# A change to a kernel

A Trainium2 kernel in raw Bass. Each change is traced through the code before it is run; then its result is given, and at the end why.

## The inputs

From the reference program:

~~~python
D_MODEL = 2048
BATCH = 1
SEQ = 512
DEPTH = 1
MEM_LEN = 256
MIX_W = D_MODEL
LRU_W = MIX_W // 4
LRU_BLOCKS = 4
LRU_CONV = 4
LRU_C = 8.0
ML_W = 3 * MIX_W // 8
ML_HEADS = 4
ML_DH = ML_W // ML_HEADS
ML_QKV_BLOCK = 4
ML_CONV = 4
ML_CHUNK = 128
MO_W = MIX_W - LRU_W - ML_W
MO_HEADS = 6
MO_DH = MO_W // MO_HEADS
MOBA_BLOCK = 256
MOBA_TOPK = 3
MOBA_Q_CHUNK = 16
XA_HEADS = 4
XA_DH = 128
XA_W = XA_HEADS * XA_DH
RMS_EPS = 1e-6
LN_EPS = 1e-5
NEG_INF = -1e30
SPLIT_SIZES = (LRU_W, LRU_W, ML_W, ML_W, ML_W, ML_HEADS, ML_HEADS, MO_W, MO_W, MO_W, MO_W)
IN_COLS = sum(SPLIT_SIZES)
SPLIT_POINTS = tuple(int(v) for v in np.cumsum(SPLIT_SIZES)[:-1])
N_MEM = 256
EPS = 1e-6
NEG = -1e30
POOL_WINDOWS = (2, 4, 8, 16)
POOL_GROUPS = 4
POOL_GW = D_MODEL // 8
POOL_W = POOL_GROUPS * POOL_GW
SWA_CONFIGS = ((128, 1), (512, 4), (2048, 16))
SWA_GROUPS = 3
SWA_HPG = 4
SWA_HEADS = SWA_GROUPS * SWA_HPG
HEAD_DIM = 128
SWA_QKV = SWA_HEADS * HEAD_DIM
BLK = 128
GLA_HEADS = 4
def setup_inputs(seed=0):
    out = dict(first_inputs(seed))
    for name, value in second_inputs(seed + 1).items():
        if name != "x":
            out[name + "_2"] = value
    return out
def setup_inputs(seed=0):
    import zlib
    import numpy as np
    out = dict(_drawn_inputs(seed))
    spreads = {}
    factors = {'lru_ba': 8.0,
     'lru_bx': 8.0,
     'ml_conv_b': 3.846,
     'ml_bi': 8.0,
     'ml_norm_g': 5.972,
     'xa_norm_g': 8.0,
     'mem_norm_g': 8.0,
     'g_mem_2': 8.0,
     'pool_scale_2': 21.849,
     'w_alpha_2': 4.757,
     'b_alpha_2': 8.0,
     'g_gla_2': 8.0,
     'w_br_swa_2': 3.183}
    for name, (base, spread) in spreads.items():
        noise = np.random.default_rng([zlib.crc32(name.encode()), seed]).standard_normal(out[name].shape)
        drawn = base * np.exp(spread * noise) if base else spread * noise
        out[name] = jnp.asarray(drawn.astype(out[name].dtype))
    for name, factor in factors.items():
        out[name] = (out[name] * factor).astype(out[name].dtype)
    return out
~~~

## The kernel

This version passes the check below. Parts that the changes do not touch are left out, as marked.

~~~python
from contextlib import ExitStack
import concourse.bass as bass
from concourse import mybir
ALU = mybir.AluOpType
ACT = mybir.ActivationFunctionType
AX = mybir.AxisListType.X
F32 = mybir.dt.float32
F32R = mybir.dt.float32r
U32 = mybir.dt.uint32
P = 128
T = 512
NT = T // P
D = 2048
KT = D // P
M = 256
# ... lines 16 to 29 left out
GLA_HEADS, GLA_DK, GLA_DV, GLA_CHUNK = 4, 128, 256, 64
# ... lines 31 to 37 left out
PHASES = [("kv", 32, 2), ("lru", 16, 8), ("ml", 36, 18), ("moba", 48, 24), ("wout", 32, 16),
# ... lines 39 to 72 left out
        self.sem, self.names = sem, names.split()
# ... lines 74 to 76 left out
class Chain:
    def __init__(self, eng, sem):
        self.eng, self.sem, self.base, self.n = eng, sem, 0, 0
# ... lines 80 to 83 left out
    def inc(self, ins):
        ins.then_inc(self.sem, 1)
        self.n += 1
    def enter(self, i, per):
        self.before = self.base + self.n
# ... lines 89 to 92 left out
def build(nc, a, out, stop=None):
    with ExitStack() as ctx:
        base = (nc.sbuf_base + 63) // 64 * 64
        place = [base]
        def take(size):
            at = place[0]
            place[0] += (size + 63) // 64 * 64
            return at
        def at(name, shape, offset, dt=F32):
            return nc.alloc_sbuf_tensor_at(name, shape, dt, offset=offset)
        def keep(name, shape, dt=F32):
# ... lines 104 to 106 left out
            return at(name, shape, take(n), dt)
        class Region:
            def __init__(self, *stretches):
                self.stretches = [list(s) for s in stretches]
            def __call__(self, name, shape, dt=F32):
# ... lines 112 to 115 left out
                for s in self.stretches:
                    if s[0] + n <= s[1]:
                        s[0] += n
                        return at(name, shape, s[0] - n, dt)
# ... lines 120 to 123 left out
        ht_hi = at("ht_hi", [P, KT, T], ht_hi_at, F32R)
        ht_lo = at("ht_lo", [P, KT, T], ht_lo_at, F32R)
# ... lines 126 to 128 left out
        xy_at = take(KT * T * 4)
        xy = at("xy", [P, KT, T], xy_at)
        kv1_at = take(8192)
        k1, v1 = at("k1", [P, 4, M], kv1_at), at("v1", [P, 4, 2, P], kv1_at + 4096)
        kv2_at = take(8192)
        k2, v2 = at("k2", [P, 4, M], kv2_at), at("v2", [P, 4, 2, P], kv2_at + 4096)
        dist = keep("dist", [P, T])
        ident = keep("ident", [P, P])
# ... lines 137 to 150 left out
        S = [psum(f"s{i}") for i in range(4)]
        TB = [psum("t0"), psum("t1")]
        def sem(name):
            return ctx.enter_context(nc.semaphore(name))
# ... lines 155 to 171 left out
        def wait(eng, ev, name, task=0):
            eng.wait_ge(ev.sem, ev.value(name, task))
        pro = Region((m_at, m_end))
        mem_tok = pro("mem_tok", [P, 4, D])
        x_t = at("x_t", [P, KT, T], m_at)
        stack = [pro(f"stack{i}", [P, P]) for i in range(3)]
        lru_wa, lru_wx = pro("lru_wa", [P, 4, P]), pro("lru_wx", [P, 4, P])
        x_tok = at("x_tok", [P, NT, D], xy_at)
# ... lines 180 to 182 left out
        unread = at("unread", [P, D], kv1_at)
        r_diag = at("r_diag", [P, 8, P], kv2_at)
        x_n = [at(f"x_n{i}", [P, T], kv2_at + 4096 + 2048 * i) for i in range(2)]
# ... lines 186 to 190 left out
        ml = Region((m_at, m_at + 27648), (m_at + 32768, m_end))
        mb = Region((m_at + 27648, m_at + 32768))
        m_up, m_uc = ml("m_up", [P, 3 + T]), ml("m_uc", [P, T])
        m_q, m_k = ml("m_q", [P, 4, T]), ml("m_k", [P, 3, T])
# ... lines 195 to 208 stand in the diff
        a_st = mo("a_st", [P, 12])
        a_strip = mo("a_strip", [P, T])
        nrm = Region((m_at, m_end))
# ... lines 212 to 215 left out
        b_l = [nrm("b_l0", [P, 1024]), at("b_l1", [P, 1024], m_at + 8192)]
# ... lines 217 to 221 left out
        gf_row = at("gf_row", [P, D], m_at)
        lr_at = m_at + 7 * 2048
        lr_raw, lr_w = at("lr_raw", [P, KT, 16], lr_at), at("lr_w", [P, KT * 32 + 96], lr_at + 1024, F32R)
        x3u = at("x3u", [P, NT, T], lr_at + 4096 + 64)
        n_diag = at("n_diag", [P, NT, P], o_at)
        g_vt = at("g_vt", [P, NT, GLA_HEADS * GLA_DV], xy_at)
# ... lines 228 to 239 stand in the diff
        e_th, e_tmp = [mg("e_th0", [P, T]), mg("e_th1", [P, T])], mg("e_tmp", [P, T])
        yh = at("yh", [P, 8, T], m_at, F32R)
        yl = at("yl", [P, 8, T], m_at + 16384, F32R)
        y_f = at("y_f", [P, 8, T], m_at + 16384)
# ... lines 244 to 255 left out
        p_w = at("p_w", [P, 4, 2, 2, P], kv1_at)
# ... lines 257 to 265 left out
        c_l = at("c_l", [P, 1024], kv1_at)
        c_pt = at("c_pt", [P, 2, T], kv1_at + 4096)
        x3t = at("x3t", [P, NT, D], m_at)
        g_row = at("g_row", [P, D], m_at + 32768)
        y_tok = at("y_tok", [P, NT, D], xy_at)
# ... lines 271 to 282 left out
        def need(eng, s, n):
            if ready(n):
                eng.wait_ge(s, n)
# ... lines 286 to 295 left out
        in_ss, in_root, in_rec, in_diag, r_rows, r_mem_kept = [sem(f"in_{n}") for n in "ss root rec diag rows mem_kept".split()]
# ... lines 297 to 301 left out
        mlg_pe, mlg_act, mlg_dve = events("mlg_pe", "gates g"), events("mlg_act", "ln rows gc"), \
            events("mlg_dve", "rows")
        ml_pe = events("ml_pe", "qk0 v0 qk1 v1 qk2 la0 lb0 v2 o0 la1 o1 sa0 sb0 sc0 lb1 num0 o2 sa1 sb1 sc1 num1 "
                       "y0 y1 y2")
        ml_act = events("ml_act", "th0 q0 th1 vt0 q1 th2 vt1 q2 o0 f0 d0 vt2 o1 f1 d1 o2 z0 z1 root z2")
# ... lines 307 to 312 stand in the diff
        gla_yd = events("gla_yd", "y0 y1")
        lr_in, lr_hi, lr_ready, glr_done, glr_kept = [sem(n) for n in "lr_in lr_hi lr_ready glr_done glr_kept".split()]
        gv_done, gv_act, gv_dve = sem("gv_done"), sem("gv_act"), sem("gv_dve")
        gf_in, x2_t, x2_sq, x2_sq3 = [sem(n) for n in "gf_in x2_t x2_sq x2_sq3".split()]
# ... lines 317 to 326 left out
        ml_gate, ml_conv, ml_var = events("ml_gate", "rows"), sem("ml_conv"), sem("ml_var")
# ... lines 328 to 345 left out
        BANKS = [S, [proj[0], proj[1], TB[0], TB[1]]]
        VB = [[TB[0], TB[1], proj[0], proj[1]], S]
        MEM_V, MEM_K, X_BANK = [proj, S[0:2]], [TB, S[2:4]], [proj[0], proj[1], TB[0], TB[1]]
# ... lines 349 to 351 left out
        def gla_kv(c):
            bank = (S[1], S[2], S[3], TB[1])[2 * (c % 2) + c // 4]
# ... lines 354 to 364 left out
        def stack_rows(eng, s, part=slice(None)):
            rows, r = [], 0
            for name, n in STACKS[s]:
                rows.append((name, r, n))
                r += n
            for name, r, n in rows[part]:
# ... lines 371 to 374 left out
        def _(sp):
            def half(b, j, src, n=P, ks=8, off=0, s=None):
                slot = j % RING
                if s is None:
                    need(sp, lo_done, th(b, j) - RING)
# ... lines 380 to 393 left out
            def kv_rows(j):
                need(sp, lo_done, j + 1 - RING)
# ... lines 396 to 429 left out
            for pair in range(ML_PAIRS):
                for u in range(9):
                    c = (C_ML_U, C_ML_O, C_ML_Z)[u // 3] + 384 * pair + P * (u % 3)
                    unit(H4["ml"], 18 * pair + 2 * u, w1, c)
# ... lines 434 to 465 left out
            def merge_loads(name, w_branch, branch):
# ... lines 467 to 469 left out
                def body(b, i, last=False):
                    for t in range(4):
                        if t < 3 or not last:
                            gate(b, 2 + 3 * t, i * 4 + (t + 1))
                        half(b, 4 + 3 * t if t < 3 or not last else 11, w_branch[:, bass.ds((i * 4 + t + 1) * P - P, P)])
# ... lines 475 to 542 left out
        def _(pe):
            def bank_wait(b, q):
                need(pe, bank_free[q % 2], b + q // 2)
            def accumulate(b, j, dst, kts, kk, hi, lo, cols, first, last, fresh=None, done=True, step=1, part=False):
                slot = j % RING
                pe.wait_ge(lo_done, th(b, j))
                for n, kt in enumerate(kts):
# ... lines 550 to 554 left out
                    for m, (w, x) in enumerate(((wh, hi), (wh, lo), (wl, hi))):
                        ins = pe.matmul(dst, w, x[:, kt, c0:c1], start=first and n == 0 and m == 0,
                                        stop=last and n == len(kts) - 1 and m == 2)
# ... lines 558 to 572 left out
            def transposes(dst, srcs):
                for n, src in enumerate(srcs):
                    k, m = src.shape
                    ins = pe.transpose(dst[0:m, n * P:n * P + k], src, ident[0:k, 0:k])
# ... lines 577 to 580 left out
            def params(dst, stacks):
                at_col = 0
                for s in stacks:
                    n = sum(x[1] for x in STACKS[s])
                    ins = pe.transpose(dst[:, at_col:at_col + n], stack[s][0:n, :], ident[0:n, 0:n])
# ... lines 586 to 629 left out
            for n in range(WARM):
                pe.transpose(S[3][:, n % NT * P:n % NT * P + P], ident[:], ident[:])
# ... lines 632 to 681 left out
            qb = Q2["ml"]
            for pr in range(ML_PAIRS):
                def signal(ins, name):
                    assert ml_pe.names.index(name) == order[0], name
                    order[0] += 1
                    ins.then_inc(ml_pe.sem, 1)
                order = [0]
                h0, q0 = 18 * pr, 9 * pr
                def ml_unit(u, behind={}):
                    unit(H4["ml"], h0 + 2 * u, qb, q0 + u, behind=behind)
                def ml_qkv(x):
# ... lines 693 to 701 left out
                    for m, src in enumerate((m_uc[:], m_uc[:], m_up[:, 3:3 + T])):
                        ins = pe.matmul(S[m][:], m_bd[:, m, x, :], src, start=True, stop=True)
                    signal(ins, f"qk{x}")
                def ml_v(x):
# ... lines 706 to 708 left out
                    signal(transposes(TB[0], blocks(m_hf[:, x * T:(x + 1) * T])), f"v{x}")
                def ml_o(x):
# ... lines 711 to 717 left out
                    signal(transposes(TB[(1, 0, 0)[x]], blocks((m_uc, m_up, m_uc)[x][:, 3 * (x % 2):3 * (x % 2) + T])), f"o{x}")
                def ml_rows(hh):
                    h = 2 * pr + hh
                    if hh:
                        wait(pe, ml_act, "d0", pr)
# ... lines 723 to 734 stand in the diff
                    wait(pe, ml_dve, "k2", pr)
                    wait(pe, ml_act, "q2", pr)
                    for name, bank, parts in (("a", (S[0], S[2]), ((0, 0),)), ("b", (S[1], S[3]), ((1, 0), (3, 384))),
                                              ("c", (S[2], TB[1]), ((2, 0),))):
# ... lines 739 to 749 left out
                        signal(ins, f"s{name}{hh}")
                def ml_num(hh):
# ... lines 752 to 756 left out
                    signal(ins, f"num{hh}")
                def ml_y():
                    wait(pe, ml_dve, "hn", pr)
                    for x in range(3):
                        signal(transposes(S[x], [m_hr[:, c, x * P:(x + 1) * P] for c in range(NT)]), f"y{x}")
                ml_unit(0, {} if pr else {2: lambda: lru_gates(LRU_BLOCKS - 1)})
                if pr == 0:
                    wait(pe, ml_gate, "rows")
# ... lines 765 to 776 left out
                if pr == 0:
                    wait(pe, mlg_act, "rows")
                    transposes(TB[1], blocks(m_g)).then_inc(mlg_pe.sem, 1)
# ... lines 780 to 803 left out
            def probs_t(n, l, geo, ts):
                offs = [sum(g[1] for g in geo[:t]) * P for t in range(NT)]
                for t in ts:
# ... lines 807 to 809 left out
                    transposes(TB[t % 2], [l[:, offs[t] + x * P:offs[t] + (x + 1) * P] for x in range(geo[t][1])]
# ... lines 811 to 819 left out
            def v_t(y, v):
                pe.wait_ge(*y)
                transposes(TB[0], blocks(v)).then_inc(att_vt, 1)
            def tok(t):
                return lambda b: t[:, b * P:(b + 1) * P]
            def moba_head(b, qb, i, last=False):
# ... lines 826 to 833 left out
                unit(b, 6, qb, 3, behind={1: moba_scores} if last else {
                    1: moba_scores, 11: lambda: moba_probs(i, (0, 1)), 14: lambda: moba_probs(i, (2, 3))})
                if not last:
# ... lines 837 to 884 left out
            def xa_probs(h, ts):
                n = (A_XA + h) * 4
                for t in ts:
# ... lines 888 to 890 left out
                    transposes(TB[t % 2], [b_l[h % 2][:, (2 * t + blk) * P:(2 * t + blk + 1) * P] for blk in range(2)]
# ... lines 892 to 914 left out
            token_sums(Z_X1 + KT, n_acc, TB[1])
# ... lines 916 to 990 left out
            for blk in range(2):
                for t in range(NT):
                    ins = v_rows(blk, t, [KT - 2, KT - 1])
# ... lines 994 to 1001 stand in the diff
                for p2 in range(4):
                    o = (S[0], TB[0])[p2 // 2]
                    c0 = (p2 % 2) * 256
# ... lines 1005 to 1018 left out
            def gla_scores(i):
                wait(pe, gla_dve, "kk", i)
                transposes(TB[0], blocks(g_kk)).then_inc(gla_pe.sem, 1)
# ... lines 1022 to 1033 left out
            def low_rank():
                pe.wait_ge(lr_ready, 1)
                pe.wait_ge(gv_act, 2)
                narrow(TB[1][:], lr_w, 32, HT_H2).then_inc(glr_done, 1)
            for i in range(GLA_HEADS):
                last = i == GLA_HEADS - 1
# ... lines 1040 to 1043 left out
                else:
                    unit(b, 0, qb, 0, fresh=HT_H2, among=low_rank)
                    pe.wait_ge(gv_dve, 2)
                    pe.wait_ge(glr_kept, 1)
# ... lines 1048 to 1051 left out
                unit(b, 4, qb, 2, among=(lambda: gla_scores(i)) if last else None)
                if last:
# ... lines 1054 to 1058 left out
                if last:
# ... lines 1060 to 1062 left out
            def merge(name, yh0, behind=None):
# ... lines 1064 to 1068 left out
                def four(i, begun=True, last=False):
                    b, qb = i * 3 + b0, i * 4 + q0
                    for t in range(4):
                        if t < 3 or not last:
# ... lines 1073 to 1075 left out
                        if t < 3 or not last:
                            branch(b, 4 + 3 * t, qb, 2 * t + 1, proj[1])
                        else:
                            branch(b, 11, qb, 2 * t + 1, TB[0])
# ... lines 1080 to 1114 left out
            def swa_probs(i, x):
# ... lines 1116 to 1119 left out
                transposes(TB[x % 2], [w_l[:, c:c + P] for c in range(c0, c1, P)]).then_inc(swa_pe.sem, 1)
# ... lines 1121 to 1234 left out
        def _(act):
# ... lines 1236 to 1284 left out
            for kt in range(KT):
# ... lines 1286 to 1296 left out
                if 12 <= kt < 14:
                    act.wait_ge(in_rec, 1)
                    for t in range(4 * kt - 48, 4 * kt - 44):
                        act.activation(r_diag[:, t, :], ident[:], ACT.Copy, scale=r_in[:, t:t + 1]).then_inc(in_diag, 1)
# ... lines 1301 to 1374 left out
            for pr in range(ML_PAIRS):
                order = [0]
                def signal(ins, name):
                    assert ml_act.names.index(name) == order[0], name
                    order[0] += 1
                    ins.then_inc(ml_act.sem, 1)
# ... lines 1381 to 1460 left out
                if pr == 0:
                    wait(act, mlg_dve, "rows")
# ... lines 1463 to 1465 left out
                if pr == 0:
                    wait(act, mlg_pe, "g")
                    act.activation(m_gc[:], TB[1][:].rearrange("p (c n) -> p c n", n=P), ACT.Copy).then_inc(mlg_act.sem, 1)
# ... lines 1469 to 1487 left out
                signal(act.activation(m_sm[:, 24:32], m_mv[:, :, 1], ACT.Sqrt, bias=eps_ln), "root")
# ... lines 1489 to 1504 left out
            def copies(n, pt, geo):
                for t, (b0, nb) in enumerate(geo):
                    act.wait_ge(att_p, n * 4 + t + 1)
                    act.activation(pt[:, b0:b0 + nb, t * P:(t + 1) * P], TB[t % 2][:, 0:nb * P].rearrange("p (b n) -> p b n", n=P),
# ... lines 1509 to 1512 left out
            def moba_head(b, i, begun, last=False):
# ... lines 1514 to 1522 left out
                act.activation(a_vt[:], TB[0][:], ACT.Copy).then_inc(att_vc, 1)
# ... lines 1524 to 1528 left out
                if last:
# ... lines 1530 to 1589 left out
            def xa_copies(h, ts):
                for t in ts:
                    act.wait_ge(att_p, (A_XA + h) * 4 + t + 1)
                    act.activation(b_pt[:, t * M:(t + 1) * M], TB[t % 2][:, 0:M], ACT.Copy).then_inc(att_c, 1)
# ... lines 1594 to 1601 left out
            act.activation(x_r, TB[1][:, 0:16].rearrange("p (t c) -> p t c", c=4)[:, :, 0], ACT.Sqrt, scale=1.0 / D,
                           bias=eps_rms).then_inc(norm_root, 1)
            act.dma_start(gf_row[:], a["final_norm_g"].rearrange("(o d) -> o d", o=1).to_broadcast([P, D])).then_inc(gf_in, 16)
# ... lines 1605 to 1631 left out
            def x2_square(g, t):
                act.wait_ge(x2_t, 4 * g + t + 1)
                need(act, x2_sq, 4 * g + t)
                act.activation(n_t0[:], S[t][:], ACT.Square, accum_out=n_ss[:, 4 * t + g:4 * t + g + 1]).then_inc(x2_sq, 1)
            def x3_square(g, t):
                act.wait_ge(x3_kept, 4 * g + t + 1)
                need(act, x2_sq3, 4 * g + t)
# ... lines 1639 to 1667 left out
            act.wait_ge(x2_ms, 1)
            act.activation(small[:, 40:48], small[:, 40:48], ACT.Sqrt).then_inc(x2_root, 1)
            act.wait_ge(lr_in, 16)
# ... lines 1671 to 1678 stand in the diff
            def v_kept(blk):
                for t in range(2):
                    act.wait_ge(gv_done, 4 * blk + t + 1)
                    act.activation(g_vt[:, t, blk * T:blk * T + T], VB[blk][t][:], ACT.Copy, scale=r_h2[:, t:t + 1]
                                   ).then_inc(gv_act, 1)
            for k in range(KT):
                ahead(H4["gv"], k + 2, 1)
                if k == KT - 2:
# ... lines 1687 to 1692 stand in the diff
                b0, q0 = H4[name], Q2[name]
                def gate(b, j, q, n, t):
                    unit_in(b, j + 1)
                    need(act, bank_free[1], q)
# ... lines 1697 to 1699 left out
                def four(i, last=False):
                    b = i * 3 + b0
                    for t in range(4):
                        if t < 3 or not last:
# ... lines 1704 to 1719 left out
            def gla_root(i):
                wait(act, gla_pe, "o", i)
                for p2 in range(4):
                    o = (S[0], TB[0])[p2 // 2][:, (p2 % 2) * 256:(p2 % 2) * 256 + 256]
# ... lines 1724 to 1729 left out
            def gla_kkt(i):
                wait(act, gla_pe, "kk", i)
                act.activation(g_kkt[:], TB[0][:].rearrange("p (c n) -> p c n", n=P), ACT.Copy).then_inc(gla_kkt_done, 1)
            def gla_logs(i):
                act.wait_ge(gla_zp, i + 1)
# ... lines 1735 to 1740 left out
            def gla_exps(i):
                act.wait_ge(gla_bc, i + 1)
                link.inc(act.activation(g_e[:], g_b[:], ACT.Exp, scale=1.0 / 16))
                link.inc(act.activation(g_y[:], g_b[:], ACT.Exp, scale=-1.0 / 16))
                link.inc(act.activation(g_x[:], g_x[:], ACT.Exp, scale=1.0 / 16))
                act.activation(g_dec[i % 2], g_b[:].rearrange("p (c n) -> p c n", n=64)[:, :, 63], ACT.Exp,
                               scale=1.0 / 16).then_inc(gla_ex, 1)
            for i in range(GLA_HEADS):
                last = i == GLA_HEADS - 1
# ... lines 1750 to 1758 left out
                    gla_highs(i - 1)
                else:
                    ahead(b, 2)
# ... lines 1762 to 1767 stand in the diff
                else:
                    gla_gate(i, 0)
                    gla_kkt(i)
                    gla_logs(i + 1)
                ahead(b, 6)
                if not last:
# ... lines 1774 to 1815 left out
            def swa_copy(i, x):
                wait(act, swa_pe, f"p{x}", i)
                c0, c1 = SWA_SETS[x]
                act.activation(w_pt[:, x % 2, 0:c1 - c0], TB[x % 2][:, 0:c1 - c0], ACT.Copy).then_inc(swa_act.sem, 1)
# ... lines 1820 to 1823 left out
            def swa_head(b, i, before):
                for g in range(SWA_GROUPS + 1):
# ... lines 1826 to 1843 left out
                    act.activation(w_vt[:, g, :], TB[0][:], ACT.Copy).then_inc(att_vc, 1)
# ... lines 1845 to 1880 left out
            def merge_sm_gate(b, qb, i, t, x):
                unit_in(b, 5 * t + 1 + 2 * x)
                need(act, bank_free[x], qb + 2 * t)
# ... lines 1884 to 1938 left out
            act.dma_start(g_row[:], a["g_post_2"][0:1, :].to_broadcast([P, D])).then_inc(g_row_in, 16)
            def y2_squares(fb, t):
                need(act, y2_act, 4 * fb + t)
# ... lines 1942 to 1965 left out
            link(act.activation(y_v, eps_rms.to_broadcast([P, 4]), ACT.Sqrt))
# ... lines 1967 to 1970 left out
        def _(dve):
            link = Chain(dve, dve_chain)
            MUL, ADD, SUB, MAX, MIN = ALU.mult, ALU.add, ALU.subtract, ALU.max, ALU.min
# ... lines 1974 to 1990 left out
            def mem_low(k):
                dve.wait_ge(mem_hi, k + 1)
                dve.scalar_tensor_tensor(ht_lo[:, k, 0:M], S[k % 2][:, 0:M], col("mem_norm_g", k),
                                         ht_hi[:, k, 0:M].bitcast(F32), MUL, SUB).then_inc(mem_ready[0], 1)
            def mem_both(k):
# ... lines 1996 to 1998 left out
                dve.scalar_tensor_tensor(ht_lo[:, k, M:T], src, col("g_mem", k), ht_hi[:, k, M:T].bitcast(F32), MUL, SUB
# ... lines 2000 to 2024 left out
            def mem_keys(x):
                for b, bank in enumerate(MEM_K[x]):
                    rows = r_mem[:, M * x:M * x + M].rearrange("p (o n) -> p o n", o=1).to_broadcast([P, 2, M])
                    ins = dve.tensor_tensor((k1, k2)[x][:, 2 * b:2 * b + 2, :], bank[:].rearrange("p (h n) -> p h n", n=M),
                                            rows, MUL)
# ... lines 2030 to 2041 left out
            def low(t, base, ht0, k):
                dve.wait_ge(norm_hi, ht0 + k + 1)
                dve.wait_ge(norm_t, base + k + 1)
                dve.tensor_tensor(ht_lo[:, k, :], t[k % 2][:], ht_hi[:, k, :].bitcast(F32), SUB).then_inc(ht_ready, 1)
# ... lines 2046 to 2065 left out
            link.inc(dve.memset(mlg_w[:, KT * 16:].bitcast(F32), 0.0))
# ... lines 2067 to 2082 left out
            def lru_back(qb, i):
# ... lines 2084 to 2087 left out
                link.inc(dve.tensor_scalar(l_a[:], l_q[:], -1.0, 1.0, MUL, ADD))
                dve.scalar_tensor_tensor(l_s[:], l_q[:], 2.0, l_q[:], SUB, MUL).then_inc(lru_dve.sem, 1)
# ... lines 2090 to 2095 left out
                dve.scalar_tensor_tensor(xy[:, i, :], l_sz[:], 0.5, l_tr[:], MUL, MUL).then_inc(lru_dve.sem, 1)
            lru_front(H4["lru"], Q2["lru"], 0)
            dve.wait_ge(mlg_hi, 1)
            hi8 = mlg_w[:, 0:KT * 16].rearrange("p (k n) -> p k n", n=16)
# ... lines 2100 to 2105 stand in the diff
            link(dve.tensor_scalar(mask4, block_of, 0.0, None, ALU.is_le))
            link(dve.scalar_tensor_tensor(mask4, block_of, -3.0, mask4, ALU.is_ge, MUL))
            def ml_blocks(pr):
                for m in range(3):
                    for x in range(3):
                        src = m_wd[:, m, 3 * pr + x:3 * pr + x + 1, :].to_broadcast([P, 32, 4])
                        link.inc(dve.tensor_tensor(m_bd[:, m, x, :].rearrange("p (b o) -> p b o", o=4), src, mask4, MUL))
# ... lines 2113 to 2122 left out
            dve.tensor_copy(gate_rows[0:16, :], S[3][0:16, :]).then_inc(ml_gate.sem, 1)
            lru_back(LRU_BLOCKS - 1 + Q2["lru"], LRU_BLOCKS - 1)
            wait(dve, lru_dve, "y", LRU_BLOCKS - 1)
            phase_end()
            link.inc(dve.memset(m_q[64:P, 1, :], 0.0))
# ... lines 2128 to 2133 stand in the diff
                order = [0]
                def signal(ins, name):
                    assert ml_dve.names.index(name) == order[0], name
                    order[0] += 1
                    ins.then_inc(ml_dve.sem, 1)
# ... lines 2139 to 2142 left out
                def ml_conv_silu(x):
# ... lines 2144 to 2148 left out
                    conv(m_uc[:], m_up, lambda j: par[:, PARAM["ml_conv_w"] + 6 * j + k:PARAM["ml_conv_w"] + 6 * j + k + 1],
                         col("ml_conv_b", k)).then_inc(ml_conv, 1)
                    wait(dve, ml_act, f"th{x}", pr)
                    signal(dve.scalar_tensor_tensor(m_uc[:], m_hf[:, x * T:(x + 1) * T], 1.0, m_uc[:], ADD, MUL), f"uc{x}")
                def ml_kv(x):
                    wait(dve, ml_pe, f"qk{x}", pr)
                    signal(dve.tensor_scalar(m_k[:, x, :], S[1][:], 0.5 * ML_DH ** -0.5, None, MUL), f"k{x}")
                    signal(dve.tensor_copy(m_hf[:, x * T:(x + 1) * T], S[2][:]), f"v{x}")
                def ml_ot(x):
                    wait(dve, ml_pe, f"o{x}", pr)
                    t0 = four(TB[(1, 0, 0)[x]][:])
                    if x == 0:
                        ins = dve.tensor_scalar(m_h[:, :, 0, 0:P], t0, 1.0, 0.5, ADD, MUL)
                    elif x == 1:
                        link.inc(dve.tensor_scalar(m_h[:, :, 0, P:ML_DH], t0[:, :, 0:64], 1.0, 0.5, ADD, MUL))
# ... lines 2164 to 2166 left out
                    signal(ins, f"ot{x}")
                def ml_weights(hh):
                    wait(dve, ml_act, f"d{hh}", pr)
                    for name, bank, at0, n in (("a", (S[0], S[2]), 0, T), ("b", (S[1], S[3]), T, T),
                                               ("c", (S[2], TB[1]), 2 * T, T // 2)):
                        wait(dve, ml_pe, f"s{name}{hh}", pr)
                        e = m_e[hh][:, at0:at0 + n]
                        signal(dve.tensor_tensor(e, bank[hh][:, 0:n], e, MUL), f"e{name}{hh}")
                def ml_heads(hh):
# ... lines 2176 to 2180 left out
                    for x in range(2):
                        ins = dve.scalar_tensor_tensor(dd[:, 2 * x:2 * x + 2], dens[x], -1.0, m_gc[:, 2 * x:2 * x + 2, k0],
                                                       MUL, MAX)
                        if x == 0:
                            link.inc(ins)
                    link(ins)
                    for x in range(2):
                        ins = dve.tensor_tensor(dd[:, 2 * x:2 * x + 2], dd[:, 2 * x:2 * x + 2], dens[x], MAX)
                        if x == 0:
                            link.inc(ins)
                    link(ins)
                    link(dve.reciprocal(dd, dd))
                    for t in range(NT):
                        h = m_h[:, t, hh, :]
                        ins = dve.scalar_tensor_tensor(h, m_out(hh, t)[:, 0:ML_DH], dd[:, t:t + 1], h, MUL, MUL)
                        if t < NT - 1:
                            link.inc(ins)
                    signal(ins, f"h{hh}")
                def ml_spread(hh):
                    wait(dve, ml_dve, f"h{hh}", pr)
                    dve.wait_ge(dve_chain, link.base + link.n)
                    for t in range(NT):
                        ins = dve.bn_stats(m_sm[:, 6 * t:6 * t + 6], m_h[:, t, hh, :])
                        if t < NT - 1:
                            link.inc(ins)
                    link(ins)
                    for t in range(NT):
                        ins = dve.bn_aggr(m_mv[:, 2 * t + hh, :], m_sm[:, 6 * t:6 * t + 6])
                        if t < NT - 1:
                            link.inc(ins)
# ... lines 2211 to 2219 left out
                if pr == 0:
                    wait(dve, mlg_act, "ln")
                    link(dve.scalar_tensor_tensor(r_f[0:4, :], r_f[0:4, :], 0.0, r_b[0:4, :], MIN, SUB))
                    for c in range(NT):
                        cc = slice(c * P, (c + 1) * P)
                        link(dve.tensor_tensor_scan(r_b[0:4, cc], ones[0:4, :], r_f[0:4, cc],
                                                    r_b[0:4, c * P - 1:c * P] if c else 0.0, MUL, ADD))
                    link(dve.tensor_tensor(m_g[0:4, :], r_ig[0:4, :], r_b[0:4, :], SUB))
# ... lines 2228 to 2233 stand in the diff
                wait(dve, ml_pe, "v2", pr)
                ml_ot(0)
                ml_ot(1)
# ... lines 2237 to 2250 left out
                for k in range(8):
                    h = m_h[:, k // 2, k % 2, :]
                    ins = dve.tensor_scalar(h, h, m_mv[:, k, 0:1], rs[:, k:k + 1], SUB, MUL)
                    if k < 7:
                        link.inc(ins)
                signal(ins, "hn")
                ml_z(2)
                for x in range(3):
# ... lines 2259 to 2263 left out
                    if x < 2:
                        link.inc(ins)
                signal(ins, "y")
# ... lines 2267 to 2311 left out
            def lows(x, ht0, scale, tiles=range(KT)):
                for k in tiles:
                    dve.wait_ge(norm_hi, ht0 + k + 1)
                    hi = ht_hi[:, k, :].bitcast(F32)
                    if scale is None:
                        ins = dve.tensor_tensor(ht_lo[:, k, :], x[:, k, :], hi, SUB)
                    else:
                        ins = dve.scalar_tensor_tensor(ht_lo[:, k, :], x[:, k, :], scale, hi, MUL, SUB)
# ... lines 2320 to 2337 left out
            def x1_lows(ks):
                for k in ks:
                    dve.wait_ge(norm_hi, HT_X1 + k + 1)
                    dve.scalar_tensor_tensor(ht_lo[:, k, :], xy[:, k, :], col("xa_norm_g", k), ht_hi[:, k, :].bitcast(F32),
                                             MUL, SUB).then_inc(ht_ready, 1)
# ... lines 2343 to 2356 left out
            def rounded(y, hi, lo, y_from):
                dve.wait_ge(yh_hi, y_from)
                dve.tensor_tensor(lo, y, hi.bitcast(F32), SUB).then_inc(yh_ready, 1)
# ... lines 2360 to 2385 left out
            link.inc(dve.memset(lr_w[:, KT * 32:].bitcast(F32), 0.0))
# ... lines 2387 to 2393 left out
            def u_low(k):
                dve.wait_ge(norm_hi, HT_U + k + 1)
                dve.scalar_tensor_tensor(ht_lo[:, k, :], xy[:, k, :], col("g_pre", k), ht_hi[:, k, :].bitcast(F32),
                                         MUL, SUB).then_inc(ht_ready, 1)
# ... lines 2398 to 2420 left out
            for t in range(NT):
                dve.tensor_scalar(n_diag[:, t, :], ident[:], r_h2[:, t:t + 1], None, MUL).then_inc(h2_diag, 1)
            dve.wait_ge(lr_hi, 1)
            hi16 = lr_w[:, 0:KT * 32].rearrange("p (k n) -> p k n", n=32)
            dve.tensor_tensor(hi16[:, :, 16:32], lr_raw[:], hi16[:, :, 0:16].bitcast(F32), SUB).then_inc(lr_ready, 1)
# ... lines 2426 to 2428 left out
            for c in range(1, 4):
                link.inc(dve.tensor_copy(g_mask[:, c, :], gm))
            link.inc(dve.memset(g_at[:], 0.0))
# ... lines 2432 to 2449 left out
                dve.scalar_tensor_tensor(t[k % 2][:], xy[:, k, :], col("g_pre", k), n_rstd[:], MUL, MUL).then_inc(norm_t, 1)
                if k:
                    low(t, KT, HT_H2, k - 1)
# ... lines 2453 to 2459 stand in the diff
                dve.sem_inc(bank_free[x], 1)
            def gla_state(i):
                wait(dve, gla_pe, "kv", i)
# ... lines 2463 to 2471 left out
            def gla_y(i):
# ... lines 2473 to 2475 left out
                for p2 in range(4):
                    o = (S[0], TB[0])[p2 // 2][:, (p2 % 2) * 256:(p2 % 2) * 256 + 256]
                    ins = dve.tensor_scalar(g_o[:, p2, :], o, g_rs[:, p2:p2 + 1], None, MUL)
                    if p2 < 3:
                        link.inc(ins)
                ins.then_inc(gla_dve.sem, 1)
            def gla_tiles(i):
# ... lines 2483 to 2486 left out
                for x in range(2):
                    wait(dve, gla_act, f"hi{x}", i)
                    y = y_f[:, 2 * i + x, :]
                    dve.tensor_tensor(yl[:, 2 * i + x, :], y, yh[:, 2 * i + x, :].bitcast(F32), SUB).then_inc(yh_ready, 1)
            def gla_decay(i):
                dve.wait_ge(gla_ln, i + 1)
                link(dve.scalar_tensor_tensor(g_x[:], g_x[:], 0.0, g_e[:], MIN, SUB))
                for h in range(2):
                    tt = slice(h * 256, h * 256 + 256)
                    link.inc(dve.tensor_tensor_scan(g_b[:, tt], g_keep[:], g_x[:, tt], 0.0, MUL, ADD))
                dve.wait_ge(dve_chain, link.base + link.n)
                b8 = g_b[:].rearrange("p (c n) -> p c n", n=64)
                dve.tensor_tensor(g_x[:].rearrange("p (c n) -> p c n", n=64), b8[:, :, 63:64].to_broadcast([P, 8, 64]),
                                  b8, SUB).then_inc(gla_bc, 1)
            gla_decay(0)
            for i in range(GLA_HEADS):
                last = i == GLA_HEADS - 1
# ... lines 2504 to 2512 left out
                if i:
                    gla_y(i - 1)
                    if last:
# ... lines 2516 to 2521 stand in the diff
                wait(dve, gla_dve, "kt", i)
                dve.sem_inc(bank_free[1], 1)
                dve.sem_inc(gla_dve.sem, 1)
                if last:
# ... lines 2526 to 2528 left out
                wait(dve, gla_pe, "at", i)
                dve.copy_predicated(g_at[:], g_mask[:].bitcast(U32), four(S[0][:])).then_inc(gla_dve.sem, 1)
                if last:
# ... lines 2532 to 2540 left out
            def merged(n, b, qb, t, first, j=None):
# ... lines 2542 to 2544 left out
                src = proj[1] if j is None else TB[0]
# ... lines 2546 to 2567 left out
            link(dve.tensor_tensor(three, far, ident[:].rearrange("p (c i) -> p c i", c=4), MUL))
            link(dve.tensor_reduce(own, apart, AX, ADD))
            link(dve.tensor_scalar(three, far, own, None, SUB))
# ... lines 2571 to 2573 left out
            link(dve.tensor_scalar(t, t, ROUND, 16.0, SUB, MUL))
# ... lines 2575 to 2577 left out
            link(dve.tensor_copy(apart.rearrange("p (s c t) -> p s c t", s=8, c=4), ident[:].rearrange("p (c t s) -> p s c t", c=4, t=4)))
            link(dve.tensor_reduce(sums, apart.rearrange("p (n t) -> p n t", t=4), AX, ADD))
            link(dve.tensor_copy(w_fwd[:].rearrange("p (n b) -> p n b", b=4),
                                 sums.rearrange("p (n o) -> p n o", o=1).to_broadcast([P, 32, 4])))
            link(dve.tensor_copy(apart.rearrange("p (c s b) -> p c s b", s=8, c=4), ident[:].rearrange("p (s c b) -> p c s b", c=4, b=4)))
            link(dve.tensor_reduce(sums, apart.rearrange("p (n b) -> p n b", b=4), AX, ADD))
            link(dve.tensor_copy(w_bwd[:].rearrange("p (c t s) -> p c t s", c=4, t=4),
                                 sums.rearrange("p (c o s) -> p c o s", c=4, o=1).to_broadcast([P, 4, 4, 8])))
            link(dve.tensor_reduce(w_mod4, ident[:].rearrange("p (s b) -> p b s", b=4), AX, ADD))
            link(dve.tensor_reduce(w_sel[:, 0:16], ident[:].rearrange("p (n s) -> p n s", s=8), AX, ADD))
# ... lines 2588 to 2597 left out
            def swa_logits(i, g):
                slope = swa_slopes[:, bass.ds(i + 4 * g, 1)]
                if g:
                    wait(dve, swa_pe, f"s{g}", i)
                    lt = w_l[:, SWA_COLS[g]:SWA_COLS[g + 1]].rearrange("p (b m) -> p b m", b=4)
                    strip = (w_strip4, w_strip16)[g - 1][:].rearrange("p (o m) -> p o m", o=1).to_broadcast([P, 4, P])
# ... lines 2604 to 2612 left out
            def swa_shares(i):
                wait(dve, swa_act, "e2", i)
                dve.tensor_tensor(w_spread[:, 0:64].rearrange("p (t n) -> p t n", t=4),
                                  w_far.rearrange("p (o n) -> p o n", o=1).to_broadcast([P, 4, 16]),
                                  w_part8.rearrange("p (t o) -> p t o", o=1).to_broadcast([P, 4, 16]), MUL).then_inc(swa_dve.sem, 1)
                wait(dve, swa_pe, "natural", i)
                sel = w_sel[:].rearrange("p (n b) -> p n b", b=4)
                of4 = w_mod4.rearrange("p (o b) -> p o b", o=1).to_broadcast([P, 16, 4])
# ... lines 2621 to 2623 left out
                top2 = w_top.rearrange("p (o t) -> p o t", o=1).to_broadcast([P, 2, 4])
# ... lines 2625 to 2627 left out
                link(dve.tensor_tensor(w_wt[:, 0:4], w_top, w_near[:, 0:4], SUB))
                dve.tensor_tensor(wt2, top2, nat[:, 0], SUB).then_inc(swa_dve.sem, 1)
                wait(dve, swa_act, "w", i)
                link.inc(dve.tensor_tensor(w_den[:, 0:4], w_near[:, 4:8], w_wt[:, 0:4], MUL))
# ... lines 2632 to 2634 left out
                top3 = w_top.rearrange("p (o t) -> p o t", o=1).to_broadcast([P, 3, 4])
# ... lines 2636 to 2638 left out
                dve.tensor_tensor(w_spread[:, 64:96].rearrange("p (b n) -> p b n", b=4),
                                  w_a[:, 4:12].rearrange("p (o n) -> p o n", o=1).to_broadcast([P, 4, 8]),
                                  w_mod4.rearrange("p (b o) -> p b o", o=1).to_broadcast([P, 4, 8]), MUL).then_inc(swa_dve.sem, 1)
            def swa_classes(i):
                wait(dve, swa_pe, "back", i)
                sel = w_sel[:, 0:32].rearrange("p (n t) -> p n t", t=4)
                of8 = w_part8.rearrange("p (o t) -> p o t", o=1).to_broadcast([P, 8, 4])
# ... lines 2646 to 2811 left out
~~~

## The check

Each version is built for the chip and then run in the instruction-level simulator with its race detector on. The run must end, and the outputs must be finite and agree with the reference within bounds. A version can fail by a data race, a semaphore race, a deadlock, NaN or inf, wrong values, a read of memory that it has not written, or a refusal by the build. The simulator fills memory that was never written with NaN and refuses most reads of bytes that still belong to an earlier tile.

## Change 1, to the kernel above

~~~diff
--- before.py
+++ after.py
@@ -195,14 +195,16 @@
         m_h = ml("m_h", [P, NT, 2, ML_DH])
         m_e = [at("m_e0", [P, 1280], xy_at + 10 * 2048), ml("m_e1", [P, 1280])]
         m_bd = mb("m_bd", [P, 3, 3, P])
-        m_neg = mb("m_neg", [P, P])
+        m_neg = mb("m_neg", [P, P], F32R)
         m_v = ml("m_v", [P, NT, 2, ML_DH + 1])
         m_sm = ml("m_sm", [P, 72])
+        i_r, r_sel = ml("i_r", [P, P], F32R), ml("r_sel", [P, 4], F32R)
         m_wd, m_bdmask = at("m_wd", [P, 3, 6, 4], xy_at + 7 * 2048), at("m_bdmask", [P, P], xy_at + 8 * 2048)
         mr = Region((xy_at + 10 * 2048, xy_at + 16 * 2048))
         r_ig, r_f, r_b, r_r = [mr(f"r_{n}", [P, T]) for n in "ig f b r".split()]
         m_g, m_gc = mr("m_g", [P, T]), mr("m_gc", [P, NT, P])
-        m_vc = m_uc
+        r_sp = at("r_sp", [P, T], xy_at + 13 * 2048, F32R)
+        r_fh = at("r_fh", [P, T], xy_at + 11 * 2048, F32R)
         mo = Region((m_at, m_end))
         a_v, a_q, a_k, a_vt, a_z = [mo(f"a_{n}", [P, T]) for n in "v q k vt z".split()]
         a_l, a_pt = mo("a_l", [P, 1280]), mo("a_pt", [P, NT, T])
@@ -228,12 +230,12 @@
         gl = Region((kv1_at, kv1_at + 8192), (m_at + 32768, m_end), (xy_at + 16384, xy_at + 32768))
         g_kkt, g_at, g_mask = [gl(f"g_{n}", [P, NT, P]) for n in "kkt at mask".split()]
         g_keep = gl("g_keep", [P, T // 2])
-        g_wh = gl("g_wh", [32, P])
+        g_wh, g_wr = gl("g_wh", [96, P]), gl("g_wr", [96, P], F32R)
         g_st = gl("g_st", [P, 7, GLA_DV])
         g_z = gl("g_z", [P, 2, T])
         g_o = at("g_o", [P, NT, GLA_DV], gl.stretches[2][0])
         g_kt, g_kk, g_x, g_b, g_e, g_y, g_qt = [gl(f"g_{n}", [P, T]) for n in "kt kk x b e y qt".split()]
-        g_lr = gl("g_lr", [32, T])
+        g_lr = gl("g_lr", [96, T], F32R)
         g_dec = [small[:, 20:28], small[:, 28:36]]
         g_sq, g_rs = small[:, 36:40], small[:, 44:48]
         mg = Region((m_at + 32768, m_end))
@@ -307,6 +309,7 @@
         ml_dve = events("ml_dve", "uc0 k0 v0 uc1 k1 v1 uc2 k2 v2 ot0 ot1 ea0 eb0 ec0 h0 ot2 ea1 eb1 ec1 h1 hn y")
         gla_pe = events("gla_pe", "kk at kv o ot")
         gla_wh, gla_zp, gla_ln, gla_bc, gla_ex = [sem(f"gla_{n}") for n in "wh zp ln bc ex".split()]
+        gla_w_hi, gla_w_split, mlg_split = sem("gla_w_hi"), sem("gla_w_split"), sem("mlg_split")
         gla_act = events("gla_act", "z0 z1 sq root hi0 hi1")
         gla_kkt_done, gla_qt = sem("gla_kkt_done"), sem("gla_qt")
         gla_dve = events("gla_dve", "kt kk at st o")
@@ -723,12 +726,12 @@
                     elif pr:
                         wait(pe, ml_dve, "h1", pr - 1)
                     else:
-                        wait(pe, ml_gate, "rows")
-                    signal(pe.matmul(S[3][:], ident[0:4, h:h + 1].to_broadcast([4, P]), r_r[0:4, :],
+                        pe.wait_ge(mlg_split, 1)
+                    signal(pe.matmul(S[3][:], r_sel[0:36, h:h + 1].to_broadcast([36, P]), r_sp[0:36, :],
                                      start=True, stop=True), f"la{hh}")
                 def ml_mask(hh):
                     wait(pe, ml_act, f"f{hh}", pr)
-                    signal(pe.matmul(S[3][:].rearrange("p (c n) -> p c n", n=P), ident[:],
+                    signal(pe.matmul(S[3][:].rearrange("p (c n) -> p c n", n=P), i_r[:],
                                      m_neg[:].rearrange("p (c n) -> p c n", c=1).to_broadcast([P, NT, P]),
                                      start=False, stop=True, skip_group_check=True), f"lb{hh}")
                 def ml_scores(hh):
@@ -994,8 +997,8 @@
                     if blk == 0 or t < NT - 1:
                         ins.then_inc(gv_done, 1)
             def gla_z(i):
-                pe.wait_ge(gla_wh, 32 * i + 32)
-                pe.matmul(S[3][:], g_wh[:], g_lr[:], start=True, stop=True).then_inc(gla_zp, 1)
+                pe.wait_ge(gla_w_split, i + 1)
+                pe.matmul(S[3][:], g_wr[:], g_lr[:], start=True, stop=True).then_inc(gla_zp, 1)
             def gla_o(i):
                 wait(pe, gla_dve, "st", i)
                 v = g_vt[:, :, i * GLA_DV:(i + 1) * GLA_DV]
@@ -1671,8 +1674,12 @@
             act.activation(lr_w[:, 0:KT * 32].rearrange("p (k n) -> p k n", n=32)[:, :, 0:16], lr_raw[:], ACT.Copy
                            ).then_inc(lr_hi, 1)
             def wh_load(i):
-                for r in range(2):
+                need(act, gla_w_split, i)
+                for r in range(6):
                     act.dma_start(g_wh[16 * r:16 * r + 16, :], a["w_alpha_2"][0][:, i * P:(i + 1) * P]).then_inc(gla_wh, 16)
+            def wh_high(i):
+                act.wait_ge(gla_wh, 96 * i + 96)
+                act.activation(g_wr[:], g_wh[:], ACT.Copy).then_inc(gla_w_hi, 1)
             wh_load(0)
             act.wait_ge(r_pe, 1)
             act.activation(n_rstd[:], S[3][:], ACT.Copy).then_inc(r_kept, 1)
@@ -1687,6 +1694,7 @@
                     v_kept(0)
                 act.wait_ge(norm_t, KT + k + 1)
                 act.activation(ht_hi[:, k, :], nt["t"][k % 2][:], ACT.Copy).then_inc(norm_hi, 1)
+            wh_high(0)
             v_kept(1)
             act.wait_ge(x3_out, 64)
             def merge(name, branch, parts=("first", "rest")):
@@ -1762,6 +1770,8 @@
                     gla_logs(0)
                     gla_exps(0)
                     ahead(b, 4)
+                if not last:
+                    wh_high(i + 1)
                 if last:
                     gla_kkt(i)
                     gla_gate(i, 0)
@@ -2100,6 +2110,7 @@
             dve.tensor_tensor(hi8[:, :, 8:16], mlg_raw[:], hi8[:, :, 0:8].bitcast(F32), SUB).then_inc(mlg_ready, 1)
             link.inc(dve.tensor_tensor(gate_sel[0:16, :], ident[0:16, 0:8], ident[0:16, 8:16], ADD))
             link.inc(dve.memset(m_g[:], 0.0))
+            link.inc(dve.memset(r_r[0:36, :], 0.0))
             link.inc(dve.tensor_scalar(m_neg[:], dist[:, T - P:T], 0.0, -1e30, ALU.is_lt, MUL))
             block_of = dist[:, T - P:T].rearrange("p (b o) -> p b o", o=4)[:, :, 0:1].to_broadcast([P, 32, 4])
             mask4 = m_bdmask[:].rearrange("p (b o) -> p b o", o=4)
@@ -2128,6 +2139,8 @@
             link.inc(dve.memset(m_q[0:64, 2, :], 0.0))
             link.inc(dve.memset(m_up[:, 0:3], 0.0))
             link.inc(dve.memset(m_v[:, :, :, ML_DH:ML_DH + 1], 1.0))
+            link.inc(dve.tensor_copy(i_r[:], ident[:]))
+            link.inc(dve.tensor_tensor(r_sel[0:36, :], ident[0:36, 0:4], ident[0:36, 32:36], ADD))
             dve.wait_ge(dve_chain, link.base + link.n)
             hb, qb = H4["ml"], Q2["ml"]
             for pr in range(ML_PAIRS):
@@ -2228,6 +2241,10 @@
                     link(dve.tensor_tensor_scan(r_r[0:4, :], m_g[0:4, :], m_g[0:4, :], 0.0, MAX, MAX))
                     link(dve.tensor_scalar(r_r[0:4, :], r_r[0:4, :], -1.0, None, MUL))
                     dve.tensor_tensor(r_ig[0:4, :], r_r[0:4, :], r_b[0:4, :], SUB).then_inc(mlg_dve.sem, 1)
+                    link(dve.tensor_copy(r_fh[0:4, :], r_r[0:4, :]))
+                    dve.wait_ge(mlg_dve.sem, 1)
+                    link(dve.tensor_tensor(r_sp[32:36, :], r_r[0:4, :], r_fh[0:4, :].bitcast(F32), SUB))
+                    dve.tensor_copy(r_sp[0:4, :], r_fh[0:4, :].bitcast(F32)).then_inc(mlg_split, 1)
                 ml_kv(1)
                 ml_conv_silu(2)
                 ml_kv(2)
@@ -2453,7 +2470,14 @@
             low(t, KT, HT_H2, KT - 1)
             v_kept(1)
             dve.wait_ge(glr_done, 1)
-            dve.tensor_copy(g_lr[:], TB[1][0:32, :]).then_inc(glr_kept, 1)
+            link.inc(dve.tensor_copy(g_lr[0:32, :], TB[1][0:32, :]))
+            link(dve.tensor_copy(g_lr[64:96, :], TB[1][0:32, :]))
+            dve.tensor_tensor(g_lr[32:64, :], TB[1][0:32, :], g_lr[0:32, :].bitcast(F32), SUB).then_inc(glr_kept, 1)
+            def w_split(i):
+                dve.wait_ge(gla_w_hi, i + 1)
+                need(dve, gla_zp, i)
+                dve.tensor_tensor(g_wr[64:96, :], g_wh[64:96, :], g_wr[64:96, :].bitcast(F32), SUB).then_inc(gla_w_split, 1)
+            w_split(0)
             def gla_gate(i, x):
                 wait(dve, gla_act, f"z{x}", i)
                 link(dve.scalar_tensor_tensor(g_z[:, x, :], g_z[:, x, :], 1.0, proj[x][:], ADD, MUL))
@@ -2516,6 +2540,8 @@
                         wait(dve, gla_pe, "ot", i - 1)
                     else:
                         gla_tiles(i - 1)
+                if not last:
+                    w_split(i + 1)
                 unit_in(b, 3)
                 dve.tensor_tensor(g_kt[:], proj[1][:], g_y[:], MUL).then_inc(gla_dve.sem, 1)
                 link(dve.tensor_tensor(g_kk[:], proj[1][:], g_x[:], MUL))
~~~

### Trace

1. Hunks in order.
- Allocation: `m_neg` becomes F32R; new `i_r` and `r_sel` in `ml`; `r_sp` at xy+13*2048 and `r_fh` at xy+11*2048; the name `m_vc` goes.
- `gl`: `g_wh` and `g_lr` grow to 96 rows, `g_lr` is F32R, `g_wr` is new.
- Semaphores: `gla_w_hi`, `gla_w_split`, `mlg_split`.
- PE: la reads `r_sel`/`r_sp` with K=36 after `mlg_split`; lb reads `i_r`; `gla_z` reads `g_wr` after `gla_w_split`.
- ACT: `wh_load` issues six DMAs; `wh_high` is new, called once before `v_kept(1)` and once per head but the last.
- DVE: memset of `r_r[0:36]`, writes of `i_r` and `r_sel`, the gate-row split, the three-part `g_lr`, `w_split`.

2. Space. In `gl`, the first stretch is 8192 bytes: `g_kkt`, `g_at`, `g_mask` take 6144, `g_keep` 1024 gives 7168, `g_wh` 512 gives 7680, `g_wr` 512 gives exactly 8192. The test `s[0] + n <= s[1]` admits equality. Before the change the last 512 bytes took no later tensor (`g_st` is 7168, the rest 2048 or more), so nothing else moves. `ml` grows by 512 + 64 bytes; its sum is not formed here.

3. Aliases. `mr` starts at xy+10*2048, in tiles: `r_ig` 10, `r_f` 11, `r_b` 12, `r_r` 13, `m_g` 14, `m_gc` 15. So `r_sp` is `r_r` and `r_fh` is `r_f`, byte for byte. `m_e0` runs from xy+20480 for 5120 bytes to 25600; `r_sp` begins at 26624, so only `r_fh` is overwritten by it.

4. Does the split destroy `r_r` too early? DVE does `link` on the -1 multiply, then `r_ig = r_r - r_b` raises `mlg_dve`. `r_fh[0:4]` is written from `r_r` and linked; `r_f` was last read by the scan, itself linked. `dve.wait_ge(mlg_dve.sem, 1)` closes the read by `r_ig`. `r_sp[32:36] = r_r[0:4] - r_fh[0:4]` is linked, and only then is `r_sp[0:4]` overwritten, with `mlg_split` on it. The explicit waits matter, since the Trainium skill's Vector engine page says the DRAIN does not make a same-engine read after write safe; each pair here has one. ACT's work after `mlg_dve` "rows" is at 1463 to 1465, left out; whether it names `r_r` is not visible, and the printed producer of "rows" is `r_ig`.

5. Are all 36 rows written before PE reads? `dve.memset(r_r[0:36, :], 0.0)` fills rows 4 to 31 through the aliased F32 tensor, and rows 32 to 35 and 0 to 3 are replaced. `r_sel[0:36] = ident[0:36, 0:4] + ident[0:36, 32:36]`: for h=2, rows 2 and 34 are 1, others 0, so the product is hi + lo of row 2. Correct. The memset lands in tile 13 during LRU, whose outputs are tiles 0 to 3; x_tok's t=3 stretch covers both tile 13 and tile 14, and the neighbouring `m_g` memset already writes the later columns of that stretch, so the same ordering serves.

6. PE's wait. The old `wait(pe, ml_gate, "rows")` also guarded S[3] against the `gate_rows` copy. The same wait stands printed earlier in PE's stream, under the first `if pr == 0:` after `ml_unit(0...)`, so S[3] remains guarded. `mlg_split` is raised before `ml_kv(1)`, so DVE needs only "ln" from ACT, as before. For pr=1, la0 waits `h1` and `r_sp` is intact: y tiles up to 9 and `m_e0` end below it.
`m_e0` overwriting `r_fh` follows la0, hence `mlg_split`, hence the last `r_fh` read.

7. lb. `i_r` and `r_sel` are `link.inc`ed and the `dve.wait_ge(dve_chain, ...)` precedes the pair loop; PE's la0 follows `mlg_split`, later on DVE. `m_neg` is written through an F32R output; -1e30 rounds to a finite value. Start flags on S[3] are unchanged (la start, lb without), so the accumulation semantics stay as they were. Both operands of lb and of la are F32R.

8. `g_lr`. Rows 0:32 hi and 64:96 hi come from TB[1], both chained, then rows 32:64 = TB[1] - hi with `glr_kept`. One PSUM input and one SBUF input starting at partition 0: legal. PE's `pe.wait_ge(glr_kept, 1)` in head 0 orders both TB[1] and the rows. `g_wr` rows are hi, hi, lo; against hi, lo, hi the sum is hi·hi + hi·lo + lo·hi. The two 16-row copies per 32 keep the old sum over the two lr halves.

9. `g_wh` recycling. Load 0: `need(act, gla_w_split, 0)` is void; six DMAs make 96. `wh_high(0)` waits 96, copies 96 rows, `gla_w_hi`=1. `w_split(0)` subtracts rows 64:96 in place, both SBUF inputs starting at partition 64, `gla_w_split`=1; `gla_z(0)` waits 1, `gla_zp`=1. Load 1 needs split 1, which follows both readers of `g_wh`. `wh_high(1)` waits 192. Load 3 needs split 3; total 384 = 96*3+96. Six DMAs share one semaphore, but every wait is for the full count and no later set is issued before it, so the DMA page's warning about partial counts does not bite.

10. Is `g_wr` overwritten while PE reads it? `wh_high(1)` in iteration 0 follows `gla_logs(0)`, which does `act.wait_ge(gla_zp, i + 1)`, 1. In iteration 1, `wh_high(2)` follows `gla_logs(1)` at the end of iteration 0, `gla_zp` 2. In iteration 2, `wh_high(3)` follows `gla_logs(2)`. Closed.

11. Could the new DVE wait close a cycle? Iteration i: DVE does `gla_y(i-1)`, `gla_tiles(i-1)`, then `w_split(i+1)`, which waits ACT's `wh_high(i+1)`. ACT reaches that after `gla_highs(i-1)`, needing DVE's `gla_tiles(i-1)`, and for i=0 after `gla_exps(0)`, needing `gla_decay(0)`, which precedes the loop. The call site of `wh_load(i+1)` and of `gla_z(i+1)` is left out; `wh_load(i+1)` must precede `wh_high(i+1)`. A load issued after `gla_zp` i+1 fits in `gla_logs(i)` or beside it, ahead of `wh_high(i+1)`. No printed line puts it later.

12. Weighing: no fault follows from the printed lines. The riskiest new access is `r_sp[0:4]` written over `r_r[0:4]`, closed by `dve.wait_ge(mlg_dve.sem, 1)` and the link on the lo rows. Residual doubt rests on hidden call sites and the sum of `ml`. The forecast is a pass.

Verdict before the run: it passes the check (chance of passing: 81 in 100).

### Result

The version read memory that it had not written, or went out of bounds.

~~~text
RuntimeError: Attempt to read data for sbuf tensor r_sp_116 (id: 73) accessed memory that's potentially conflicting with
  - r_r_113 (line 102, 
~~~

## Trying a fix

The message, cut after "(line 102,", refuses a read through `r_sp_116` of bytes that still belong to `r_r_113`. Both tensors start at xy_at + 13 * 2048. The matmul la reads `r_sp[0:36, :]`, but the change writes only `r_sp[32:36, :]` and `r_sp[0:4, :]` under that name. Rows 4 to 31 hold the zeros of `dve.memset(r_r[0:36, :], 0.0)`, written under the other name, so 28 of 36 rows are not `r_sp` data. That memset set the fault off; step 5 counted it as a write of `r_sp`. A repair has to write those rows through `r_sp`, after the last read of `r_r[0:4]`, which shares rows 0 to 3. The place between the lo subtraction and the hi copy does this from partition 0. `r_fh` reads only rows it wrote itself, so it needs no mending.

~~~diff
--- before.py
+++ after.py
@@ -2111,5 +2111,4 @@
             link.inc(dve.tensor_tensor(gate_sel[0:16, :], ident[0:16, 0:8], ident[0:16, 8:16], ADD))
             link.inc(dve.memset(m_g[:], 0.0))
-            link.inc(dve.memset(r_r[0:36, :], 0.0))
             link.inc(dve.tensor_scalar(m_neg[:], dist[:, T - P:T], 0.0, -1e30, ALU.is_lt, MUL))
             block_of = dist[:, T - P:T].rearrange("p (b o) -> p b o", o=4)[:, :, 0:1].to_broadcast([P, 32, 4])
@@ -2245,4 +2244,5 @@
                     dve.wait_ge(mlg_dve.sem, 1)
                     link(dve.tensor_tensor(r_sp[32:36, :], r_r[0:4, :], r_fh[0:4, :].bitcast(F32), SUB))
+                    link(dve.memset(r_sp[0:32, :].bitcast(F32), 0.0))
                     dve.tensor_copy(r_sp[0:4, :], r_fh[0:4, :].bitcast(F32)).then_inc(mlg_split, 1)
                 ml_kv(1)
~~~

Rows 0 to 31 and 32 to 35 are now all written through `r_sp` before `mlg_split`. The lo subtraction is linked and `mlg_dve` has been waited for, so the memset overwrites no pending read of `r_r`; its own link orders the hi copy. No space or semaphore total grows, and the chain counts itself. The doubt left is a hidden ACT read of `r_r`, or a second fault in the later gla phase. A pass is the likelier outcome. Chance of passing: 80 in 100.

The patched version passed the check.

The run confirms the naming fault and found nothing behind it, though the patched version was not run on a chip. By the printed lines only the check is quieted: rows 4 to 31 held zeros before too. "after the last read of `r_r[0:4]`" is no requirement: a clear through `r_sp` before the scan would do, since the scan writes rows 0 to 3 before they are read. The split stays; a linked step now precedes `mlg_split`. Neither hunk was tested alone.

## Why change 1 failed

The check refuses most reads through a tensor of bytes last written under another name; the rule comes from the check's text and the message. Before the change, la read `r_r[0:4, :]`, written under that very name.

By the addresses in the code, the failing and the patched version give the matmul the same bytes, so a chip would read zeros in rows 4 to 31: only the checker objects (not run on a chip).

The trace in hindsight. Step 5 went wrong: "`dve.memset(r_r[0:36, :], 0.0)` fills rows 4 to 31 through the aliased F32 tensor". It took a write under `r_r` as good for a read under `r_sp`. Step 3 had already found the two names on the same bytes, and the check's text says that most reads of bytes that still belong to an earlier tile are refused. Listing the writers of `r_sp` by name gives 8 of the 36 rows read. Step 12's "no fault follows from the printed lines" falls with step 5, since the printed lines were enough to find this one.

Step 9's "Six DMAs share one semaphore" holds, since each wait is for the full 96 more. Step 10 holds too: `gla_logs(i + 1)` stands in the `else` branch after `wh_high(i + 1)`, so `gla_logs(1)` comes before `wh_high(2)`. Step 11 rested on a hidden call site and so did not fully close its question; the patched version ran to the end without a deadlock.

To carry over. When a change lays a second tensor name over the same bytes, list for each read the rows written under that very name; a clearing write through the other name fills the bytes but does not count for this checker.
